# A change to a kernel

A Trainium2 kernel in raw Bass. Each change is traced through the code before it is run; then its result is given, and at the end why.

## The inputs

From the reference program:

~~~python
D_MODEL = 1024
BATCH = 1
SEQ = 512
DEPTH = 1
DEC_BATCH = 8
DEC_SEQ = 8
PAST_LEN = 4096
PAGE_SIZE = 128
N_META = 16
MLA_HEADS = 8
MLA_NOPE = 64
MLA_ROPE = 32
MLA_V = 64
MLA_KV_LORA = 256
MLA_Q_LORA = 768
MLA_SCALE = (MLA_NOPE + MLA_ROPE) ** -0.5
DSA_HEADS = 8
DSA_HEAD_DIM = 64
DSA_SCALE = DSA_HEAD_DIM ** -0.5
IDX_HEADS = 8
IDX_DIM = 64
TOPK_MAX = 256
D_FF = 2816
CONV_W = 3
ROPE_THETA = 10000.0
EPS = 1e-6
Q_BLOCK = 128
NEG_INF = -1e30
MIX_SIZES = (MLA_Q_LORA, MLA_KV_LORA, MLA_ROPE,
             DSA_HEADS * DSA_HEAD_DIM, DSA_HEADS * DSA_HEAD_DIM, DSA_HEADS * DSA_HEAD_DIM,
             IDX_HEADS * IDX_DIM, IDX_DIM, IDX_HEADS, D_MODEL, D_MODEL)
D_IN = (MLA_Q_LORA + MLA_KV_LORA + MLA_ROPE + 3 * DSA_HEADS * DSA_HEAD_DIM
        + IDX_HEADS * IDX_DIM + IDX_DIM + IDX_HEADS + 2 * D_MODEL)
kernel_name = 'mla_dsa_gated_hybrid_step'
~~~

The reference program's inputs, by name, type and shape:

~~~text
x_prompt: float32 [1, 512, 1024]
x_sample: float32 [8, 8, 1024]
cache_mla_ckv: float32 [1, 320, 128, 256]
cache_mla_kpe: float32 [1, 320, 128, 32]
cache_dsa_k: float32 [1, 320, 128, 8, 64]
cache_dsa_v: float32 [1, 320, 128, 8, 64]
cache_idx_k: float32 [1, 320, 128, 64]
state_ffn_conv: float32 [1, 8, 2, 2816]
page_table: int32 [8, 32]
meta_tokens: float32 [16, 1024]
norm1_g: float32 [1, 1024]
w_in: float32 [1, 1024, 5224]
g_q: float32 [1, 768]
g_kv: float32 [1, 256]
w_uq: float32 [1, 768, 8, 96]
w_uk: float32 [1, 256, 8, 64]
w_uv: float32 [1, 256, 8, 64]
w_br_a: float32 [1, 512, 1024]
w_br_b: float32 [1, 512, 1024]
w_o: float32 [1, 1024, 1024]
norm2_g: float32 [1, 1024]
w_ffn_g: float32 [1, 1024, 2816]
w_ffn_u: float32 [1, 1024, 2816]
ffn_conv_w: float32 [1, 3, 2816]
ffn_conv_b: float32 [1, 2816]
w_ffn_d: float32 [1, 2816, 1024]
final_g: float32 [1024]
~~~

## The kernel

This version passes the check below. Parts that the changes do not touch are left out, as marked.

~~~python
from contextlib import ExitStack
import numpy as np
import concourse.bass as bass
import concourse.mybir as mybir
F32 = mybir.dt.float32
I32 = mybir.dt.int32
U32 = mybir.dt.uint32
ACT = mybir.ActivationFunctionType
ALU = mybir.AluOpType
AX = mybir.AxisListType
D = 1024
KD = D // 128
NP = 528
NM = 16
NB = 8
NT = 8
NS = NB * NT
H = 8
# ... lines 19 to 34 left out
NCOL = 592
# ... lines 36 to 60 left out
    def sem(self, signal):
        name = SHARED.get(signal, signal)
        if name not in self.sems:
            self.sems[name] = self.ctx.enter_context(self.nc.semaphore(name))
        return self.sems[name]
    def tick(self, signal, *key, by=1):
        name = SHARED.get(signal, signal)
        self.count[name] = self.count.get(name, 0) + by
        assert (signal, *key) not in self.now or not key, (signal, key)
        self.now[(signal, *key)] = self.count[name]
        self.last.sem, self.last.value = self.sem(signal), self.count[name]
        return by
    def upto(self, signal, *key):
        return 1 if self.values is None else self.values[(signal, *key)]
# ... lines 75 to 79 left out
class Region:
    def __init__(self, mem, start, end):
        self.mem, self.at, self.end = mem, start, end
    def take(self, *shape, dtype=F32):
        n = int(np.prod(shape))
        assert self.at + n <= self.end, ("SBUF", shape, self.at + n - self.end)
        v = self.mem[:, self.at:self.at + n]
        self.at += n
        if dtype is not F32:
            v = v.bitcast(dtype)
        if len(shape) == 2:
            v = v.rearrange("p (a b) -> p a b", a=shape[0])
        elif len(shape) == 3:
            v = v.rearrange("p (a b c) -> p a b c", a=shape[0], b=shape[1])
        elif len(shape) == 4:
            v = v.rearrange("p (a b c d) -> p a b c d", a=shape[0], b=shape[1], c=shape[2])
        return v
def token_cols(m):
    return slice(128 * m, 128 * m + TW[m])
def trunk(nc, I, O, scratch, events):
    ctx = ExitStack()
    with ctx:
        S = Signals(nc, ctx, events)
        sem, tick, upto, same, last = S.sem, S.tick, S.upto, S.same, S.last
        mem = ctx.enter_context(nc.sbuf_tensor("mem", [128, 53200], F32))
        PS = ctx.enter_context(nc.psum_tensor("PS", [128, 8, 512], F32))
        K = Region(mem, 0, 31000)
# ... lines 107 to 113 left out
        gqc = K.take(6)
        g2c = K.take(KD)
# ... lines 116 to 122 stand in the diff
        qT, kT, vm = K.take(H, NCOL), K.take(H, NP), K.take(5, 512)
        lent_end = K.at
        qiT, kiT = K.take(4, NCOL), K.take(NCOL)
        qb_at = K.at
        qbT, kbT, vb = K.take(4, NCOL), K.take(4, NCOL), K.take(5, 512)
# ... lines 128 to 131 left out
        picked = K.take(TOPK_S, dtype=U32)
        picked_at = K.take(TOPK_S)
        picked_up = K.take(TOPK_S, dtype=U32)
        picked_at_up = K.take(TOPK_S)
        causal8 = K.take(8)
        pages_q = K.take(NPG, dtype=I32)
        same_b = K.take(8)
        A = Region(mem, K.at, 53200)
        hT = A.take(KD, NCOL)
        ckvT = A.take(2, NCOL)
# ... lines 142 to 147 left out
        ta, tb = A.take(512), A.take(512)
        gkv = A.take(KVL)
        wuk = A.take(2, 512)
# ... lines 151 to 189 left out
        row_no = mem[:, picks_at + ROW:picks_at + ROW + 128].bitcast(U32).rearrange("p (a b) -> p a b", a=2)
        kq_no = mem[:, picks_at + ROW + 128:picks_at + ROW + 256].bitcast(U32)
# ... lines 192 to 194 left out
        s_sel, head_max, head_sum = S2.take(H, 128 + NS), S2.take(8), S2.take(8)
        C = Region(mem, K.at, rows_at)
# ... lines 197 to 204 stand in the diff
        kpeT = [C2.take(8, 128), C.take(8, 128)]
        row_scores = [C.take(ROW) for _ in range(2)]
# ... lines 207 to 215 left out
        low, up, keep, page_f, off_f = (R.take(TOPK_S) for _ in range(5))
        offset = R.take(TOPK_S, dtype=U32)
# ... lines 218 to 250 left out
        cqT = mem[:, qb_at:qb_at + 6 * NCOL].rearrange("p (a b) -> p a b", a=6)
        junk = flat(vm)[:, 0:1024]
# ... lines 253 to 259 stand in the diff
        uq_w = [[uq_4[:, k, 384 * j:384 * j + 384] for j in range(2)] for k in range(4)]
        uq_w += [[flat(ql_s)[:, 384 * j:384 * j + 384] for j in range(2)]]
        uq_w += [[w_ring[:, j, 4096:4480] for j in range(2)]]
        slot_of = {"qi": 0, "sm": 1, "c0": 0, "c1": 1, "qb": 1, "kb": 0, "vb": 1, "g0": 0, "g1": 1, "g2": 0,
                   "g3": 1}
        gate_tiles = [(j, 4 * n + f) for n in range(2) for j in range(2) for f in range(4)]
        units += [("gt", i) for i in range(len(gate_tiles))]
        gate_out = ckvT
        banks, before = {}, {}
        user, n = [None] * 4, 0
        for u in units:
            banks[u], before[u] = [], []
            for _ in range({"cq": 2, "uq": 2, "wt": 0, "gt": 2}.get(u[0], 1)):
# ... lines 273 to 276 left out
        def turns_of(u):
            kind, m = u
            if kind not in ("qi", "sm", "cq", "uq", "wt", "qb", "kb"):
# ... lines 280 to 315 left out
        def load_x(sp, m):
            dst = x_all[:, m, :]
            if m == 0:
                sp.dma_start(dst[0:NM], I["meta_tokens"]).then_inc(sem(f"x_in{m}"), tick(f"x_in{m}", by=16))
                sp.dma_start(dst[NM:128], I["x_prompt"][0, 0:128 - NM, :]).then_inc(
                    sem(f"x_in{m}"), tick(f"x_in{m}", m, by=16))
            elif m < 4:
                sp.dma_start(dst, I["x_prompt"][0, 128 * m - NM:128 * m + 128 - NM, :]).then_inc(
                    sem(f"x_in{m}"), tick(f"x_in{m}", m, by=16))
            else:
                sp.dma_start(dst[0:NS], I["x_sample"].rearrange("b t d -> (b t) d")).then_inc(
                    sem(f"x_in{m}"), tick(f"x_in{m}", by=16))
                sp.dma_start(dst[NS:NS + 16], I["x_prompt"][0, 512 - NM:528 - NM, :]).then_inc(
# ... lines 329 to 334 left out
        def load_w(sp, name):
            w = I["w_in"][0].rearrange("(k p) n -> p k n", p=128)
            if name == "uq":
                src = I["w_uq"][0].rearrange("(k p) h n -> p k (h n)", p=128)
                sp.dma_start(uq_4, src[:, 0:4, :]).then_inc(sem("w_uq_in"), tick("w_uq_in", by=16))
                sp.dma_start(flat(ql_s)[:, 0:768], src[:, 4, :]).then_inc(sem("w_uq_in"), tick("w_uq_in", by=16))
# ... lines 341 to 354 left out
        def store_rows(gp, src, to_p, to_s, m, name):
            tp = rows2(to_p[0, 0])
            if m < 4:
                gp.dma_start(tp[128 * m:128 * m + 128, :], src).then_inc(
                    sem(f"stored_{name}_p" + (str(m) if name == "kb" else "")),
                    tick(f"stored_{name}_p" + (str(m) if name == "kb" else ""), m, by=16))
            else:
                gp.dma_start(tp[512:528, :], src[NS:NS + 16]).then_inc(
                    sem(f"stored_{name}_p" + (str(m) if name == "kb" else "")),
                    tick(f"stored_{name}_p" + (str(m) if name == "kb" else ""), m, by=16))
                gp.dma_start(rows3(to_s[0]), src[0:NS]).then_inc(sem(f"stored_{name}_s"), tick(f"stored_{name}_s", m, by=16))
        def act_unit(act, u):
            kind, m = u
            if kind in ("qi", "uq", "qb", "kb", "wt"):
# ... lines 369 to 375 left out
            elif kind == "cq":
# ... lines 377 to 381 left out
                    sem("c_squared"), tick("c_squared", m))
                act.wait_ge(sem("c_mean"), upto("c_mean", m))
# ... lines 384 to 393 stand in the diff
                    sem("unit_act"), tick("unit_act", *u))
            elif kind == "vm":
                r = slice(0, 128 if m < 4 else 16)
                act.copy(vm[r, m, :], PS[r, b[0], :]).then_inc(sem("unit_act"), tick("unit_act", *u))
            elif kind == "vb":
                r = slice(0, TW[m])
                act.copy(vb[r, m, :], PS[r, b[0], :]).then_inc(sem("unit_act"), tick("unit_act", *u))
            elif kind == "gt":
                if m >= 2:
                    act.wait_ge(sem(f"gates_stored{m % 2}"), upto(f"gates_stored{m % 2}", m - 2))
                act.activation(gate_out[:, m % 2, 0:UP_A], PS[:, b[0], 0:UP_A], ACT.Sigmoid)
                act.activation(gate_out[:, m % 2, UP_A:NCOL], PS[:, b[1], 0:UP_B], ACT.Sigmoid).then_inc(
                    sem("unit_act"), tick("unit_act", *u))
        def act_turn(act, key):
# ... lines 408 to 441 left out
            ins.then_inc(sem("turned_act"), tick("turned_act", *key))
# ... lines 443 to 452 left out
        def dve_unit(dve, link, u):
# ... lines 454 to 483 left out
            elif kind == "cq":
# ... lines 485 to 489 left out
                dve.tensor_scalar(small[r, 32 + 2 * m:33 + 2 * m], small[r, 32 + 2 * m:33 + 2 * m], 1.0 / KVL,
                                         EPS, ALU.mult, ALU.add).then_inc(
# ... lines 492 to 519 left out
        def wait_unit_read(pe, u):
            kind, m = u
            if kind in ("qi", "qb", "kb"):
                pe.wait_ge(sem("b_roped"), upto("b_roped", *u))
            elif kind == "sm":
                pe.wait_ge(sem("unit_dve"), upto("unit_dve", *u))
                pe.wait_ge(sem("wi_scaled"), upto("wi_scaled", m))
            elif kind == "cq":
                pe.wait_ge(sem("latent_normed"), upto("latent_normed", m))
            elif kind == "uq":
                pe.wait_ge(sem("q_roped"), upto("q_roped", m, 1))
            else:
                pe.wait_ge(sem("unit_act"), upto("unit_act", *u))
        def pe_unit(pe, u):
# ... lines 534 to 549 left out
            if kind in ("qi", "qb", "kb", "vb"):
# ... lines 551 to 561 left out
            elif kind == "uq":
                pe.wait_ge(sem("w_uq_in"), upto("w_uq_in", "uq"))
                pe.wait_ge(sem("turned_act"), upto("turned_act", "cq", m, 1))
                for j in range(2):
                    for k in range(6):
                        ins = pe.matmul(PS[0:n, b[j], 0:384], cqT[:, k, cols], uq_w[k][j], start=k == 0, stop=k == 5)
            elif kind == "wt":
                return
# ... lines 570 to 581 stand in the diff
                pe.wait_ge(sem("turned_act"), upto("turned_act", "uq", 4, 1))
                for h in range(H):
                    ins = pe.matmul(PS[:, b[0], 64 * h:64 * h + 64], wukT[0:64, h, 128 * m:128 * m + 128],
                                    qT[0:64, h, 512:512 + NS], start=True, stop=True)
            elif kind == "vm":
# ... lines 587 to 589 left out
                ins = groups(0, wuv, 2, ckvT, 512)
            elif kind == "gt":
# ... lines 592 to 597 left out
                                        start=k == 0, stop=k == KD - 1)
            ins.then_inc(sem("product"), tick("product", *u))
# ... lines 600 to 606 stand in the diff
            for k in range(4):
                if b < NB:
# ... lines 609 to 619 left out
        sturn_no = {key: i for i, key in enumerate(sturns)}
        latent_users = [k for k in sturns if k[0] == "c"]
        latT_no = {key: i for i, key in enumerate(latent_users)}
# ... lines 623 to 626 left out
        def wait_stored(eng, name):
            if name == "kb":
                for m in range(NTILE):
# ... lines 630 to 640 stand in the diff
                wait_stored(eng, name)
                eng.wait_ge(sem(f"stored_{name}_s"), upto(f"stored_{name}_s", 4))
        def pe_sturn(pe, key, srcs, width, right=None):
# ... lines 644 to 647 left out
            for n, src in enumerate(srcs):
                k, w = src.shape
                if right is None:
# ... lines 651 to 653 left out
            ins.then_inc(sem("sturned"), tick("sturned", key))
        def act_sturn(act, key, dst, src):
            act.wait_ge(sem("sturned"), upto("sturned", key))
            if key in latT_no and latT_no[key] >= 8:
                act.wait_ge(sem("keysT_used"), upto("keysT_used", latent_users[latT_no[key] - 8]))
            act.copy(dst, src).then_inc(sem("sturn_out"), tick("sturn_out", key))
        def new_rows(b):
            return slice(32 * (b % 4), 32 * (b % 4) + NT)
        def raw_slot(n):
            return slots[n % 8]
# ... lines 664 to 679 left out
        def pe_index(pe):
            def dots(n):
# ... lines 682 to 689 left out
                first, second = ikT[:, 2 * (no % 2), :], ikT[:, 2 * (no % 2) + 1, :]
# ... lines 691 to 710 left out
            pe.wait_ge(sem("turned_act"), upto("turned_act", "sm", 3, 0))
# ... lines 712 to 714 left out
            pe.wait_ge(sem("turned_act"), upto("turned_act", "sm", 4, 0))
# ... lines 716 to 744 left out
        def dve_index(dve, link):
# ... lines 746 to 769 left out
            dve.tensor_tensor(pick_scores[HI, HALF:ROW], PS[HI, 7, 0:NT], causal8[HI], ALU.add).then_inc(
# ... lines 771 to 784 left out
        def gp_index_loads(gp, batches):
            ik_rows = I["cache_idx_k"].rearrange("l n (q r) d -> (l n q) (r d)", q=4)
            gp.wait_ge(sem("index_ready"), upto("index_ready"))
            for b in batches:
                if b == 1:
                    gp.wait_ge(sem("x_squared"), upto("x_squared", NTILE - 1))
                if b >= 5:
                    gp.wait_ge(sem("ik_turned"), upto("ik_turned", (b - 5, 1), 1))
# ... lines 793 to 813 stand in the diff
            sp.dma_start(scratch["qT"], flat(qT)[0:96]).then_inc(sem("heads_stored"), tick("heads_stored", by=16))
            sp.wait_ge(sem("unit_act"), upto("unit_act", "kl", 0))
            sp.dma_start(scratch["kT"], flat(kT)[0:96]).then_inc(sem("heads_stored"), tick("heads_stored", by=16))
            sp.wait_ge(sem("unit_act"), upto("unit_act", "vm", 4))
            sp.dma_start(scratch["vm"][:, 0:2048], flat(vm)[:, 0:2048]).then_inc(
                sem("heads_stored"), tick("heads_stored", by=16))
            sp.dma_start(scratch["vm"][0:16, 2048:2560], flat(vm)[0:16, 2048:2560]).then_inc(
                sem("heads_stored"), tick("heads_stored", by=16))
        def sp_gates(sp):
            for b in range(NB):
                sp.dma_start(pages_q[8 * b:8 * b + 8, :], I["page_table"][b].partition_broadcast(8)).then_inc(
                    sem("tables_in"), tick("tables_in", by=16))
            for i, (j, ft) in enumerate(gate_tiles):
                sp.wait_ge(sem("unit_act"), upto("unit_act", "gt", i))
                sp.dma_start(scratch["gates"][:, j, ft, :], gate_out[:, i % 2, :]).then_inc(
# ... lines 829 to 834 stand in the diff
                    sp.dma_start(picked_at_up[0:NS], picked_at[NS:128]).then_inc(
# ... lines 836 to 841 stand in the diff
                    sem("lat_new_in"), tick("lat_new_in", by=16))
            sp.wait_ge(sem("q_b_stored"), upto("q_b_stored", 0))
# ... lines 844 to 851 stand in the diff
                slot = raw_slot(n).rearrange("p (j c) -> p j c", j=8)
                for u in range(2):
# ... lines 854 to 856 left out
            def dots(b):
                pe.wait_ge(sem("kpe_in"), upto("kpe_in", b))
                for i in range(2):
                    pe_sturn(pe, ("p", b, i), [kpe_raw[:, 128 * (4 * i + q):128 * (4 * i + q) + 128]
# ... lines 861 to 863 left out
                for k in range(4):
                    if k < 3:
# ... lines 866 to 871 stand in the diff
                        pe.wait_ge(sem("new_scored"), upto("new_scored", b - 1)) if k == 0 else pe.wait_ge(sem("scored"), upto("scored", b - 1, 3))
                    pe.wait_ge(sem("sturn_out"), upto("sturn_out", ("c", b, k, 1, 1)))
# ... lines 874 to 902 left out
            def outputs(b):
# ... lines 904 to 917 left out
                for j in range(16):
# ... lines 919 to 925 left out
                    if q == 3:
                        ins.then_inc(sem("latents_used"), tick("latents_used", 4 * b + k))
# ... lines 928 to 939 left out
            for h in range(H):
                par = slice(64 * (h % 2), 64 * (h % 2) + 64)
# ... lines 942 to 955 left out
        def act_latent(act):
# ... lines 957 to 971 left out
            def dots(b):
                if b == 0:
                    act.wait_ge(sem("zeroed"), upto("zeroed"))
                    act.wait_ge(sem("heads_stored"), upto("heads_stored"))
# ... lines 976 to 996 left out
                                  .rearrange("p (a n) -> p a n", a=2))
                if b:
# ... lines 999 to 1006 stand in the diff
                    act.dma_start(flat(vm)[0:16, 2048:2560], scratch["vm"][0:16, 2048:2560]).then_inc(
                        sem("heads_back"), tick("heads_back", by=16))
# ... lines 1009 to 1026 left out
            for b in range(NB):
                dots(b)
            turn_rows(NB - 2)
# ... lines 1030 to 1036 stand in the diff
            turn_rows(NB - 1)
            act.wait_ge(sem("o_s_done"), upto("o_s_done", 0))
            act.copy(oT_s, PS[:, 0, 0:256].rearrange("p (a n) -> p a n", a=4)).then_inc(
                sem("o_s_out"), tick("o_s_out", 0))
        PICKS = 3 * TOPK_S // 8
        picks_before = {"cq": 4, "uq": 3, "qb": 2, "kb": 2}
        pick_plan = {(k, m): n for k, n in picks_before.items() for m in range(NTILE)}
        pick_plan["qb", 0] = 16
        pick_plan["gt", 0] = PICKS - sum(pick_plan.values())
# ... lines 1046 to 1056 left out
        def find_rows(dve, link, i):
# ... lines 1058 to 1079 left out
            elif i == NPG + 1:
                dve.scalar_tensor_tensor(out=phys[q], in0=phys[q], scalar=float(PAGE), in1=off_f[q],
                                                op0=ALU.mult, op1=ALU.add).then_inc(
# ... lines 1083 to 1099 left out
        def dve_latent(dve, link):
            phase_a_done(dve)
            dve.memset(flat3(qpe_z), 0.0).then_inc(sem("zeroed"), tick("zeroed"))
            dve.tensor_tensor(fold, ident[:, 0:64], ident[:, 64:128], ALU.add).then_inc(
# ... lines 1104 to 1120 left out
            for b in range(NB):
# ... lines 1122 to 1136 left out
                dve.scalar_tensor_tensor(out=row[0:64, HALF:ROW], in0=PS[0:64, 0, 0:NT],
                                                scalar=MLA_SCALE, in1=causal8[0:64], op0=ALU.mult, op1=ALU.add).then_inc(
# ... lines 1139 to 1207 left out
        def group_read(eng, g):
            name = {"i": "relu_p_done", "f": "fold_out"}.get(g[0], "masked")
            eng.wait_ge(sem(name), upto(name, g))
        def phase_c_done(eng):
            eng.wait_ge(sem("o_s_done"), upto("o_s_done", 0))
            eng.wait_ge(sem("o_s_out"), upto("o_s_out", 0))
            eng.wait_ge(sem("picks_done"), upto("picks_done"))
        def pe_prompt(pe):
            phase_c_done(pe)
            def score(x):
# ... lines 1218 to 1220 left out
                elif kind == "a":
                    pe.wait_ge(sem("heads_back"), upto("heads_back"))
# ... lines 1223 to 1225 left out
                for g in heads_of(x):
                    h = g[2]
                    par = slice(64 * (h % 2), 64 * (h % 2) + 64)
# ... lines 1229 to 1236 left out
            def quad(x):
# ... lines 1238 to 1241 left out
                    pe.wait_ge(sem("heads_back"), upto("heads_back"))
# ... lines 1243 to 1245 left out
                for to, key_cols in ((slice(0, 512), slice(0, 512)), (slice(512, NP), slice(last_col, last_col + 16))):
                    for c in range(4):
                        h = 4 * j + c
                        par = slice(64 * (h % 2), 64 * (h % 2) + 64)
# ... lines 1250 to 1292 left out
                    pe.wait_ge(sem("vb_back"), upto("vb_back"))
# ... lines 1294 to 1358 left out
        def act_prompt(act):
# ... lines 1360 to 1380 left out
            def out(g):
# ... lines 1382 to 1390 left out
                if m == 4:
                    t = ("Q", g)
                    act.wait_ge(sem("pturned"), upto("pturned", t))
                    act.copy(probs_T[0:16, slot_p[g] + 1, 0:128], PS[0:16, 4 + pturn_no[t] % 2, 0:128]).then_inc(
# ... lines 1395 to 1418 left out
            for n, x in enumerate(pairs_p + [None] * 2):
                if x:
                    for g in heads_of(x):
                        exp(g)
                    for q in [q for q in range(3, NS, 4) if v_step[q] == n]:
# ... lines 1424 to 1426 left out
                        act.copy(v_sums, PS[:, 1, :]).then_inc(sem("v_sums_out"), tick("v_sums_out", q // 4))
# ... lines 1428 to 1439 left out
        def dve_prompt(dve, link):
# ... lines 1441 to 1464 left out
            def fold_out(x):
                dve.wait_ge(sem("scored_p"), upto("scored_p", x))
                dve.memset(score_acc[:, 0:4], DUMMY)
                dve.tensor_tensor(score_acc[:, 4:4 + NP], scores_at(x)[:, 0:NP], causal_last, ALU.add).then_inc(
# ... lines 1469 to 1489 left out
            def mask_scores(g):
# ... lines 1491 to 1503 left out
                dve.tensor_tensor_reduce(probs[:, slot_p[g], 0:keys], scores_at(g)[:, 0:keys], mask, scale, -NEG,
                                                ALU.add, ALU.min, stat_p[g][:, 0:1]).then_inc(
# ... lines 1506 to 1562 left out
            for par in range(2):
                r = slice(64 * par, 64 * par + 64)
                o = oT_b[r, :, 512:512 + NS]
                ins = dve.tensor_tensor(o, o, prod[r, 0:512].rearrange("p (a b q) -> p b a q", a=4, b=2)[:, par], ALU.add)
            ins.then_inc(sem("o_b_ready"), tick("o_b_ready"))
        def score_rows(dve, q):
# ... lines 1569 to 1575 left out
            dve.tensor_reduce(dots_k[:, :, 2 * q:2 * q + 2].rearrange("p h t -> p t h"),
                              rows[:, q % 5, :].rearrange("p (t h d) -> p t h d", t=2, h=H), AX.X, ALU.add).then_inc(
                sem("k_scored"), tick("k_scored", q))
        def sp_prompt(sp):
            phase_c_done(sp)
            wait_stored(sp, "vb")
            sp.dma_start(vb_last[0:16], O["new_v_p"][0, 0, 512:528].rearrange("l h d -> l (h d)")).then_inc(
                sem("vb_last_in"), tick("vb_last_in", by=16))
            sp.wait_ge(sem("wi_zeroed"), upto("wi_zeroed"))
            for c in range(4):
# ... lines 1586 to 1594 stand in the diff
                gp.wait_ge(sem("k_rows_found"), upto("k_rows_found"))
            if name == "v" and q == 0:
                gp.wait_ge(sem("sturn_out"), upto("sturn_out", ("n", ROWS_B)))
            if q >= 5 or name == "v":
                used = "k_scored" if name == "k" or q < 5 else "v_used"
                gp.wait_ge(sem(used), upto(used, q - 5 if q >= 5 else max(x for x in range(NS) if x % 5 == q)))
            for f in range(2):
                gp.indirect_dma_start(rows[:, q % 5, 512 * f:512 * f + 512], None, pool_rows,
                                      bass.IndirectOffsetOnAxis(ap=kq_no[:, 2 * q + f:2 * q + f + 1] if name == "k" else
                                                                row_no[:, f, q:q + 1], axis=0)).then_inc(
                    sem(f"rows_in{q % 5}"), tick(f"rows_in{q % 5}", *((name, q) if f else ()), by=16))
# ... lines 1606 to 1622 left out
        def act_sparse(act):
# ... lines 1624 to 1630 left out
            act.copy(p_new[0:NS], PS[0:NS, 2, :].rearrange("p (h q) -> p h q", h=H)).then_inc(
# ... lines 1632 to 1634 left out
            act.copy(prod[:, 0:512], PS[:, 7, :]).then_inc(sem("o_new_out"), tick("o_new_out"))
# ... lines 1636 to 1682 left out
        def load_back(sp, u):
# ... lines 1684 to 1690 left out
            sp.dma_start(gates[:, i % 4, :], scratch["gates"][:, j, ft, :]).then_inc(
                sem(f"gates_in{i % 4}"), tick(f"gates_in{i % 4}", u, by=16))
        def sp_merge(sp):
# ... lines 1694 to 1713 left out
            sp.dma_start(x2[0:NS, 4, :], I["x_sample"].rearrange("b t d -> (b t) d")).then_inc(
# ... lines 1715 to 1718 left out
            sp.dma_start(conv_rows[0:66], I["ffn_conv_w"][0].rearrange("j (f p) -> (j f) p", p=128)).then_inc(
                sem("conv_in"), tick("conv_in", by=16))
            sp.dma_start(conv_rows[66:88], I["ffn_conv_b"].rearrange("a (f p) -> (a f) p", p=128)).then_inc(
                sem("conv_in"), tick("conv_in", by=16))
            sp.wait_ge(sem("mixed"), upto("mixed", *mix_units[-1], 1))
            sp.dma_start(conv_state[0:16], I["state_ffn_conv"][0].rearrange("b j f -> (b j) f")).then_inc(
                sem("conv_in"), tick("conv_in", by=16))
            for i, x in enumerate(pieces):
# ... lines 1727 to 1741 left out
                if i == 6:
                    sp.wait_ge(sem("h2_ready"), upto("h2_ready", ("h2", 4, 1)))
                    sp.dma_start(g_row, I["final_g"].partition_broadcast(128)).then_inc(
                        sem("g_row_in"), tick("g_row_in", by=16))
            sp.wait_ge(sem("conv_turned_out"), upto("conv_turned_out", NF - 1))
            sp.dma_start(O["new_conv_s"][0].rearrange("b j f -> (b j) f"), conv_out[0:16]).then_inc(
                sem("final_store"), tick("final_store", by=16))
            sp.dma_start(O["new_conv_p"][0, 0], conv_out[16:18]).then_inc(
                sem("final_store"), tick("final_store", by=16))
            for m in range(NTILE):
                sp.wait_ge(sem("y_ready"), upto("y_ready", m))
                for part, dst in x_rows(m):
                    if dst is not None:
                        sp.dma_start(O["y_prompt"][0, dst, :], x2[part, m, :]).then_inc(
                            sem("final_store"), tick("final_store", by=16))
                if m == 4:
                    sp.dma_start(O["y_sample"].rearrange("b t d -> (b t) d"), x2[0:NS, m, :]).then_inc(
# ... lines 1759 to 1887 left out
        def act_merge(act):
# ... lines 1889 to 1898 left out
            for f in range(NF + 1):
                if f < NF:
# ... lines 1901 to 1910 left out
                    act.copy(cs[:, :, 0:2], PS[:, 6, 0:16].rearrange("p (b j) -> p b j", b=NB)).then_inc(
# ... lines 1912 to 1917 left out
                    act.copy(cp[:, 514:530], PS[:, b + 2, 576 - UP_A:UP_B]).then_inc(
# ... lines 1919 to 1923 left out
                    act.copy(last_two[:, s2, 16:18], cp[:, 528:530]).then_inc(sem("last_two_ready"), tick("last_two_ready", f))
# ... lines 1925 to 1929 left out
                if f:
                    act.wait_ge(sem("conv_turned"), upto("conv_turned", f - 1))
                    act.copy(conv_out[0:18, 128 * (f - 1):128 * f], PS[0:18, 7, 0:128]).then_inc(
# ... lines 1933 to 1943 left out
        def mean(dve, m, name):
            dve.wait_ge(sem(name + "_squared"), upto(name + "_squared", m))
            dve.tensor_scalar(small[0:TW[m], m:m + 1], small[0:TW[m], m:m + 1], 1.0 / D, EPS, ALU.mult,
                                     ALU.add).then_inc(
                sem(name + "_mean"), tick(name + "_mean", m))
        def mix(dve, link, ft, j):
# ... lines 1950 to 1953 left out
            first, second = mix_banks(i)
# ... lines 1955 to 1957 left out
            dve.tensor_tensor(o, o, g, ALU.add).then_inc(sem("mixed"), tick("mixed", ft, j, 1))
        def h2_bank(m):
            return 4 if m == 4 else 2 * (m % 2)
        def dve_merge(dve, link):
            for u in mix_units[KD:]:
                mix(dve, link, *u)
            def add_x(m):
                for n in range(2):
                    dve.wait_ge(sem("out_dots"), upto("out_dots", (n, m)))
                    x = x2[0:TW[m], m, 512 * n:512 * n + 512]
                    dve.tensor_tensor(x, x, PS[0:TW[m], 4 + 2 * (m % 2) + n, :], ALU.add).then_inc(
# ... lines 1969 to 2023 left out
            def add_y(n, m):
                dve.wait_ge(sem("y_dots"), upto("y_dots", n, m))
                x = x2[0:TW[m], m, 512 * n:512 * n + 512]
                dve.tensor_tensor(x, x, PS[0:TW[m], (5 * n + m) % 8, :], ALU.add).then_inc(
# ... lines 2028 to 2042 left out
        def _(sp):
            sp.dma_start(ident, I["c_ident"]).then_inc(sem("ident_in"), tick("ident_in", by=16))
# ... lines 2045 to 2061 left out
            sp.dma_start(wuk, I["w_uk"][0].rearrange("(c p) h n -> p c (h n)", p=128)).then_inc(
                sem("wuk_in"), tick("wuk_in", 0, by=16))
            sp.dma_start(wuv, I["w_uv"][0].rearrange("(c p) h n -> p c (h n)", p=128)).then_inc(
# ... lines 2065 to 2076 left out
        def _(gp):
            gp.dma_start(quarter, I["c_quarter"]).then_inc(sem("ptx_in"), tick("ptx_in", by=16))
            for b in range(NB):
                gp.dma_start(ptx[:, b:b + 1], bass.AP(I["page_table"].tensor, NPG * b, [[1, NPG], [0, 4]]),
                             allow_slow_non_contiguous=True).then_inc(sem("ptx_in"), tick("ptx_in", by=16))
            gp_index_loads(gp, range(5))
            for m in range(NTILE):
                gp.wait_ge(sem("ki_roped"), upto("ki_roped", m))
                store_rows(gp, kid[:, m, 0:64], O["new_ik_p"], O["new_ik_s"], m, "ki")
            gp_index_loads(gp, range(5, NB))
            for m in range(NTILE):
                gp.wait_ge(sem("latent_normed"), upto("latent_normed", m))
                store_rows(gp, lat[:, m, 0:256], O["new_ckv_p"], O["new_ckv_s"], m, "ckv")
                store_rows(gp, lat[:, m, 256:288], O["new_kpe_p"], O["new_kpe_s"], m, "kpe")
            gp.wait_ge(sem("b_roped"), upto("b_roped", "qb", 4))
# ... lines 2092 to 2101 stand in the diff
                        src, names = tok[:, units_tok[(kind, m)]], ("new_k_p", "new_k_s")
                    else:
                        gp.wait_ge(sem("unit_act"), upto("unit_act", kind, m))
                        src, names = vb[:, m, :], ("new_v_p", "new_v_s")
                    store_rows(gp, src, O[names[0]], O[names[1]], m, kind)
            for name in ("ki", "ckv", "kpe", "kb", "vb"):
# ... lines 2108 to 2118 stand in the diff
        def _(act):
            for m in range(NTILE):
# ... lines 2121 to 2127 left out
            for i, u in enumerate(units + [None]):
# ... lines 2129 to 2133 left out
                if i and u != ("cq", 0):
                    for key, _ in turns_of(units[i - 1]):
# ... lines 2136 to 2140 left out
        def _(dve):
# ... lines 2142 to 2151 left out
            for m in range(NTILE):
                r = slice(0, TW[m])
                dve.wait_ge(sem("x_squared"), upto("x_squared", m))
                dve.tensor_scalar(small[r, m:m + 1], small[r, m:m + 1], 1.0 / D, EPS, ALU.mult, ALU.add).then_inc(
# ... lines 2156 to 2161 left out
                                         ALU.mult).then_inc(
                    sem("x_scaled"), tick("x_scaled", m))
# ... lines 2164 to 2173 stand in the diff
            for u in units:
                if u == ("cq", 0):
                    dve_index(dve, link)
                for _ in range(pick_plan.get(u, 0)):
# ... lines 2178 to 2186 left out
        def _(pe):
            pe.wait_ge(sem("ident_in"), upto("ident_in"))
            def turn(key, srcs, name="turned"):
                if turn_before[key]:
                    p = turn_before[key]
                    pe.wait_ge(sem("h_ready"), upto("h_ready", p)) if p[0] == "h" else pe.wait_ge(sem("turned_act"), upto("turned_act", *p))
                bank = PS[:, turn_bank[key], :].rearrange("p (a n) -> p a n", a=4)
                for i, s in enumerate(srcs):
# ... lines 2195 to 2223 left out
            for i, u in enumerate(units + [None]):
                if u == ("cq", 0):
                    pe_index_turn(pe, index_steps[0])
                    unit_turns(("sm", 4))
# ... lines 2228 to 2234 stand in the diff
                    unit_turns(units[i - 1])
            pe_latent(pe)
# ... lines 2237 to 2239 left out
def linker(S, eng):
    def link(ins):
        ins.then_inc(S.sem("chain_dve"), S.tick("chain_dve"))
        eng.wait_ge(S.last.sem, S.last.value)
# ... lines 2244 to 2246 left out
def flat(v):
    return v.rearrange("p a b -> p (a b)")
def rows2(v):
    return v if len(v.shape) == 2 else v.rearrange("l h d -> l (h d)")
def rows3(v):
    return v.rearrange("b t c -> (b t) c") if len(v.shape) == 3 else v.rearrange("b t h d -> (b t) (h d)")
_OUTS = {
# ... lines 2254 to 2258 left out
_SCRATCH = {"q_b": (NS, 512), "gates": (128, 2, KD, NCOL), "qT": (96, H * NCOL), "kT": (96, H * NP),
# ... lines 2260 to 2284 left out
def build(nc, arrays, events):
    I = {n: nc.dram_tensor("in_" + n, a.shape, mybir.dt.from_np(a.dtype), kind="ExternalInput").ap()
         for n, a in arrays.items()}
    O = {n: nc.dram_tensor("out_" + n, s, F32, kind="ExternalOutput").ap() for n, s in _OUTS.items()}
    scratch = {n: nc.dram_tensor("tmp_" + n, s, F32).ap() for n, s in _SCRATCH.items()}
# ... lines 2290 to 2300 left out
~~~

## The check

Each version is built for the chip and then run in the instruction-level simulator with its race detector on. The run must end, and the outputs must be finite and agree with the reference within bounds. A version can fail by a data race, a semaphore race, a deadlock, NaN or inf, wrong values, a read of memory that it has not written, or a refusal by the build. The simulator fills memory that was never written with NaN and refuses most reads of bytes that still belong to an earlier tile. The race detector takes semaphore waits and drains, with what follows from them, as order. Queue order serves between TensorE's matmuls and transposes, except in the row-tile case below; on another engine it does not order a compute instruction's write after an earlier compute instruction's read, whatever the distance. It also counts as data races, when nothing orders them, two engines on one PSUM bank and 32-partition quadrant, reads included; two matmuls from different row tiles of one tiling mode into one bank and quadrant; and two Pool instructions in which different Q7 cores both read or both write the same 16 partitions, the cores being counted from each operand's start partition. A wait on an engine's compute instruction covers its earlier compute instructions. Most reads of SBUF or PSUM bytes last written under another tensor's name are refused, padding included.

## Change 1, to the kernel above

~~~diff
--- before.py
+++ after.py
@@ -116,7 +116,7 @@
         w_i = K.take(5, 8)
         ptx = K.take(NB, dtype=I32)
         idx_row = K.take(NB, dtype=U32)
-        idx_ckv = K.take(NB, 4, dtype=U32)
+        K.take(NB * 4)
         small = K.take(64)
         wuv = K.take(2, 512)
         heads_at = K.at
@@ -197,8 +197,7 @@
         C2 = Region(mem, heads_at, qb_at)
         C3 = Region(mem, sel_at, picks_at)
         vb_at = qb_at + 2 * 4 * NCOL
-        slots = [C2.take(2048) for _ in range(4)]
-        slots[3:3] = [mem[:, vb_at:vb_at + 2048]]
+        slots = [C2.take(2048) for _ in range(4)] + [mem[:, vb_at:vb_at + 2048]]
         slots += [C.take(2048) for _ in range(3)]
         keysT = C2.take(8, 512)
         kpe_raw = C2.take(1024)
@@ -253,7 +252,7 @@
         dup = flat(vm)[:, 1024:2048].rearrange("p (a b) -> p a b", a=8)
         wukT = flat(vb)[:, 0:2048].rearrange("p (a b) -> p a b", a=8)
         units = [(k, m) for k in ("qi", "sm", "cq", "uq") for m in range(NTILE)]
-        units += [("wt", 0)] + [("kn", h) for h in range(H)] + [("kl", 0), ("ql", 0), ("ql", 1)]
+        units += [("wt", 0)] + [("kn", p) for p in range(H // 2)] + [("kl", 0), ("ql", 0), ("ql", 1)]
         units += [(k, m) for k in ("vm", "qb", "kb", "vb") for m in range(NTILE)]
         chunk_at = {"qi": (C_QI, 512), "qb": (C_QB, 512), "kb": (C_KB, 512), "vb": (C_VB, 512)}
         uq_4 = mem[:, qb_at + 6 * NCOL:qb_at + 6 * NCOL + 4 * 768].rearrange("p (a n) -> p a n", a=4)
@@ -384,10 +383,14 @@
                 act.activation(small[r, 32 + 2 * m:34 + 2 * m], small[r, 32 + 2 * m:34 + 2 * m], ACT.Sqrt).then_inc(
                     sem("c_root"), tick("c_root", m))
             elif kind == "kn":
-                act.copy(kT[0:64, m, 0:512], PS[0:64, b[0], :]).then_inc(sem("unit_act"), tick("unit_act", *u))
+                act.copy(kT[0:64, 2 * m, 0:512], PS[0:64, b[0], :])
+                act.copy(kT[0:64, 2 * m + 1, 0:512], PS[64:128, b[0], :]).then_inc(
+                    sem("unit_act"), tick("unit_act", *u))
             elif kind == "kl":
-                act.copy(kT[0:64, :, 512:528], PS[0:64, b[0], 0:128].rearrange("p (h n) -> p h n", h=H)).then_inc(
-                    sem("unit_act"), tick("unit_act", *u))
+                for par in range(2):
+                    ins = act.copy(kT[0:64, par:H:2, 512:528],
+                                   PS[64 * par:64 * par + 64, b[0], 0:64].rearrange("p (h n) -> p h n", h=4))
+                ins.then_inc(sem("unit_act"), tick("unit_act", *u))
             elif kind == "ql":
                 act.copy(ql_s[:, m, :].rearrange("p (b h t) -> p h b t", b=NB, h=H),
                                 PS[:, b[0], :].rearrange("p (h b t) -> p h b t", h=H, b=NB)).then_inc(
@@ -570,12 +573,12 @@
             elif kind == "kn":
                 pe.wait_ge(sem("turned_act"), upto("turned_act", "cq", 4, 2))
                 for c in range(2):
-                    ins = pe.matmul(PS[0:64, b[0], :], wuk[:, c, 64 * m:64 * m + 64], ckvT[:, c, 0:512],
+                    ins = pe.matmul(PS[:, b[0], :], wuk[:, c, 128 * m:128 * m + 128], ckvT[:, c, 0:512],
                                     start=c == 0, stop=c == 1)
             elif kind == "kl":
-                for h in range(H):
+                for p in range(H // 2):
                     for c in range(2):
-                        ins = pe.matmul(PS[0:64, b[0], 16 * h:16 * h + 16], wuk[:, c, 64 * h:64 * h + 64],
+                        ins = pe.matmul(PS[:, b[0], 16 * p:16 * p + 16], wuk[:, c, 128 * p:128 * p + 128],
                                         ckvT[:, c, LAST:LAST + 16], start=c == 0, stop=c == 1)
             elif kind == "ql":
                 pe.wait_ge(sem("turned_act"), upto("turned_act", "wt", 0, 3))
@@ -600,7 +603,7 @@
         sturns = []
         AHEAD = 3
         ROWS_B = 0
-        K_FROM = 4
+        K_FROM = 1
         for b in range(NB + 1):
             if b < NB:
                 sturns += [("p", b, 0), ("p", b, 1)]
@@ -630,11 +633,12 @@
                     eng.wait_ge(sem(f"stored_kb_p{m}"), upto(f"stored_kb_p{m}", m))
             else:
                 eng.wait_ge(sem(f"stored_{name}_p"), upto(f"stored_{name}_p", 4))
+        def gates_done(eng):
+            for i in range(2):
+                eng.wait_ge(sem(f"gates_stored{i}"), upto(f"gates_stored{i}", len(gate_tiles) - 2 + i))
         def phase_a_done(eng):
             eng.wait_ge(sem("product"), upto("product", "gt", len(gate_tiles) - 1))
             eng.wait_ge(sem("unit_act"), upto("unit_act", "gt", len(gate_tiles) - 1))
-            for i in range(2):
-                eng.wait_ge(sem(f"gates_stored{i}"), upto(f"gates_stored{i}", len(gate_tiles) - 2 + i))
             eng.wait_ge(sem("b_roped"), upto("b_roped", "kb", 4))
             eng.wait_ge(sem("turned_act"), upto("turned_act", "kb", 4, 0))
             for name in ("ki", "ckv", "kpe", "kb"):
@@ -793,21 +797,26 @@
                 gp.indirect_dma_start(ik_raw[b % 5], None, ik_rows,
                                       bass.IndirectOffsetOnAxis(ap=idx_row[:, b:b + 1], axis=0)).then_inc(
                     sem(f"ik_in{b % 5}"), tick(f"ik_in{b % 5}", b, by=16))
-        def gp_latent_load(gp, n):
-            kpe_rows = I["cache_mla_kpe"].rearrange("l n (q r) d -> (l n q) (r d)", q=4)
-            ckv_rows = I["cache_mla_ckv"].rearrange("l n (q r) c -> (l n q) (r c)", q=16)
-            b, j = n // 4, n % 4
-            if j == 0:
-                if b:
-                    gp.wait_ge(sem("sturned"), upto("sturned", ("p", b - 1, 1)))
-                gp.indirect_dma_start(kpe_raw, None, kpe_rows,
-                                      bass.IndirectOffsetOnAxis(ap=idx_row[:, b:b + 1], axis=0)).then_inc(
-                    sem("kpe_in"), tick("kpe_in", b, by=16))
+        def sp_pages(sp, b, first, n):
+            return nc.values_load_multi_w_load_instructions(
+                I["page_table"][b:b + 1, first:first + n], engines=[mybir.EngineType.SP], min_val=0,
+                max_val=I["cache_mla_ckv"].shape[1] - 1)[1]
+        def sp_kpe_load(sp, b):
+            if b:
+                sp.wait_ge(sem("sturned"), upto("sturned", ("p", b - 1, 1)))
+            for k in range(4):
+                for i, page_no in enumerate(sp_pages(sp, b, 8 * k, 8)):
+                    src = I["cache_mla_kpe"][0, bass.ds(page_no, 1)].rearrange("o (p r) d -> (o p) (r d)", p=16)
+                    sp.dma_start(kpe_raw[16 * i:16 * i + 16, 256 * k:256 * k + 256], src).then_inc(
+                        sem("kpe_in"), tick("kpe_in", *((b,) if k == 3 and i == 7 else ()), by=16))
+        def sp_latent_load(sp, n):
+            b, k = n // 4, n % 4
             if n >= 8:
-                gp.wait_ge(sem("latents_used"), upto("latents_used", n - 8))
-            gp.indirect_dma_start(raw_slot(n), None, ckv_rows,
-                                  bass.IndirectOffsetOnAxis(ap=idx_ckv[:, b, j:j + 1], axis=0)).then_inc(
-                sem(f"ckv_in{n % 8}"), tick(f"ckv_in{n % 8}", n, by=16))
+                sp.wait_ge(sem("latents_used"), upto("latents_used", n - 8))
+            for i, page_no in enumerate(sp_pages(sp, b, 8 * k, 8)):
+                src = I["cache_mla_ckv"][0, bass.ds(page_no, 1)].rearrange("o (p r) c -> (o p) (r c)", p=16)
+                sp.dma_start(raw_slot(n)[16 * i:16 * i + 16, :], src).then_inc(
+                    sem(f"ckv_in{n % 8}"), tick(f"ckv_in{n % 8}", *((n,) if i == 7 else ()), by=16))
         def sp_heads(sp):
             sp.wait_ge(sem("turned_act"), upto("turned_act", "uq", 4, 1))
             sp.dma_start(scratch["qi"], mem[:, lent_end:qb_at]).then_inc(sem("heads_stored"), tick("heads_stored", by=16))
@@ -829,6 +838,11 @@
                     sem(f"gates_stored{i % 2}"), tick(f"gates_stored{i % 2}", i, by=16))
                 if i in (3, 7):
                     load_w(sp, f"g{i // 4 + 2}")
+                if i == 8:
+                    sp.wait_ge(sem("heads_stored"), upto("heads_stored"))
+                    sp_kpe_load(sp, 0)
+                if 9 <= i < 13:
+                    sp_latent_load(sp, i - 9)
                 if i == 5:
                     sp.wait_ge(sem("picks_done"), upto("picks_done"))
                     sp.dma_start(picked_up[0:NS], picked[NS:128]).then_inc(sem("upper_in"), tick("upper_in", by=16))
@@ -836,6 +850,7 @@
                         sem("upper_in"), tick("upper_in", by=16))
         def sp_sample(sp):
             phase_a_done(sp)
+            gates_done(sp)
             sp.dma_start(wide_tri, I["c_wide_tri"]).then_inc(sem("mask_in"), tick("mask_in", by=16))
             for b in range(NB):
                 sp.dma_start(lat_new[new_rows(b), b // 4, :], O["new_ckv_s"][0, b]).then_inc(
@@ -844,8 +859,13 @@
             for j in range(2):
                 sp.dma_start(q_tok2[NS * j:NS * j + NS], scratch["q_b"]).then_inc(
                     sem("q_tok_in"), tick("q_tok_in", by=16))
+            wait_stored(sp, "vb")
+            for b in range(1, NB):
+                sp_kpe_load(sp, b)
+                for k in range(4):
+                    sp_latent_load(sp, 4 * b + k)
         def pe_latent(pe):
-            phase_a_done(pe)
+            pe.wait_ge(sem("turned_act"), upto("turned_act", "kb", 4, 0))
             def turn(b, k):
                 n = 4 * b + k
                 pe.wait_ge(sem(f"ckv_in{n % 8}"), upto(f"ckv_in{n % 8}", n))
@@ -866,6 +886,8 @@
                         turn(b, k + 1)
                     if k == 0 and b >= 2:
                         close(b - 2)
+                    if b == 0 and k == 0:
+                        wait_unit_read(pe, ("gt", len(gate_tiles) - 1))
                     if k >= 2:
                         pe.wait_ge(sem("scored"), upto("scored", b, k - 2))
                     elif b:
@@ -999,8 +1021,7 @@
                     scale_rows(b - 1)
                 if b == NB - 1:
                     act.dma_start(mem[:, lent_end:qb_at], scratch["qi"]).then_inc(sem("qi_back"), tick("qi_back", by=16))
-                    act.dma_start(vb[:, 0:4, :], O["new_v_p"][0, 0, 0:512].rearrange("(m p) h d -> p m (h d)", p=128)
-                                  ).then_inc(sem("vb_back"), tick("vb_back", by=16))
+                    act.dma_start(flat(kT)[0:96], scratch["kT"]).then_inc(sem("heads_back"), tick("heads_back", by=16))
                     act.dma_start(flat(qT)[0:96], scratch["qT"]).then_inc(sem("heads_back"), tick("heads_back", by=16))
                     act.dma_start(flat(vm)[:, 0:2048], scratch["vm"][:, 0:2048]).then_inc(
                         sem("heads_back"), tick("heads_back", by=16))
@@ -1030,7 +1051,8 @@
             exp(NB - 1)
             outputs(NB - 1)
             act.wait_ge(sem("latents_used"), upto("latents_used", 4 * (NB - 1)))
-            act.dma_start(flat(kT)[0:96], scratch["kT"]).then_inc(sem("heads_back"), tick("heads_back", by=16))
+            act.dma_start(vb[:, 0:4, :], O["new_v_p"][0, 0, 0:512].rearrange("(m p) h d -> p m (h d)", p=128)
+                          ).then_inc(sem("vb_back"), tick("vb_back", by=16))
             act.wait_ge(sem("sel_shifted"), upto("sel_shifted"))
             act.activation(s_sel, s_sel, ACT.Exp).then_inc(sem("sel_exped"), tick("sel_exped"))
             scale_rows(NB - 1)
@@ -1586,9 +1608,6 @@
                 sp.dma_start(wi_last[32 * c:32 * c + 16], w_i[NS:NS + 16, 4, c:H:4],
                              allow_slow_non_contiguous=True).then_inc(
                     sem("wi_last_in"), tick("wi_last_in", by=16))
-        gather_times = [(5 * ((n - 8) // 4 + 1) + 3 + n % 4 / 2 if n >= 8 else 0, n, None) for n in range(3, 4 * NB)]
-        gather_times += [(max(1, K_FROM + (q - 4) * (5 * NB - K_FROM) / NS), q, q) for q in range(NS)]
-        gather_order = [x[1:] for x in sorted(gather_times, key=lambda x: (x[0], x[1]))]
         def gp_gather(gp, name, q):
             pool_rows = I[f"cache_dsa_{name}"].rearrange("l n p h d -> (l n p) (h d)")
             if name == "k" and q == 0:
@@ -2092,10 +2111,6 @@
             gp.dma_start(scratch["q_b"], tok[0:NS, units_tok[("qb", 4)]]).then_inc(
                 sem("q_b_stored"), tick("q_b_stored", 0, by=16))
             for kind in ("kb", "vb"):
-                if kind == "vb":
-                    gp.wait_ge(sem("heads_stored"), upto("heads_stored"))
-                    for n in range(3):
-                        gp_latent_load(gp, n)
                 for m in range(NTILE):
                     if kind == "kb":
                         gp.wait_ge(sem("b_roped"), upto("b_roped", kind, m))
@@ -2108,11 +2123,8 @@
                 wait_stored(gp, name)
                 gp.wait_ge(sem(f"stored_{name}_s"), upto(f"stored_{name}_s", 4))
             phase_a_done(gp)
-            for n, q in gather_order:
-                if q is None:
-                    gp_latent_load(gp, n)
-                else:
-                    gp_gather(gp, "k", q)
+            for q in range(NS):
+                gp_gather(gp, "k", q)
             for q in range(NS):
                 gp_gather(gp, "v", q)
         @block.scalar
@@ -2164,10 +2176,7 @@
             dve.wait_ge(sem("ptx_in"), upto("ptx_in"))
             link(dve.tensor_copy(ta[:, 0:NB], ptx))
             link(dve.tensor_scalar(tb[:, 0:NB], ta[:, 0:NB], 4.0, quarter[:, 0:1], ALU.mult, ALU.add))
-            dve.tensor_copy(idx_row, tb[:, 0:NB])
-            for j in range(4):
-                ins = dve.tensor_scalar(idx_ckv[:, :, j], tb[:, 0:NB], 4.0, float(j), ALU.mult, ALU.add)
-            ins.then_inc(sem("index_ready"), tick("index_ready"))
+            dve.tensor_copy(idx_row, tb[:, 0:NB]).then_inc(sem("index_ready"), tick("index_ready"))
             h_out(NTILE - 1)
             dve.wait_ge(sem("consts_in"), upto("consts_in"))
             early = 0
@@ -2228,7 +2237,7 @@
                     pe_index(pe)
                 if u:
                     pe_unit(pe, u)
-                if i == 0:
+                if i == 1:
                     for m in range(2, NTILE):
                         turn_x(m)
                 if i and u != ("cq", 0):
~~~

### Trace

1. Hunks, in order.
   - `idx_ckv` becomes an anonymous `K.take(NB * 4)`.
   - `slots`: the vb slot moves from index 3 to index 4.
   - `kn` goes from 8 units to 4 pairs, `kl` to 128-row products. This touches kT, wuk and one PSUM bank each.
   - `K_FROM` goes from 4 to 1.
   - `phase_a_done` loses the gates waits, now in `gates_done`, called by SP only.
   - The Pool gathers of latents and kpe become SP loads with page registers (`ckv_in*`, `kpe_in`).
   - `sp_gates` gains batch 0 loads at i=8 and 9..12; `sp_sample` gains the rest.
   - `pe_latent` waits only for `turned_act` kb 4, and for gt 15 later.
   - The kT and vb reloads trade places on ACT.
   - The gather order is removed, three early Pool loads are removed, the DVE index tail is shortened, and `turn_x(2..4)` moves to i==1.

2. Addresses. The filler has 32 words, as NB*4 had, so nothing in K moves. Relative to heads_at: qT 0-4736, kT 4736-8960, vm 8960-11520, qiT 11520-13888, kiT 13888-14480. C2 gives slots 0..3 at 0, 2048, 4096, 6144, keysT 8192-12288, kpe_raw 12288-13312, kpeT[0] 13312-14336. Slot 4 is vb tiles 0..3. Slots 5, 6, 7 lie at K.at+0, +2048, +4096.

3. Do the new rows match in token order? Old: partition 4i+q held tokens 32·part+8j+c. New slot k, partition 16i+p, holds page 8k+i, tokens 8p+c, which is token 1024k+8·part+c. The kpe columns 256k+32c+d of the same partition come from page 8k+i, tokens 8p+c, so kpe and ckv agree. Scores and values come from the same slots, and a permutation of past keys does not alter the softmax sum. The index keys still use `idx_row` and their own order. Sizes: 8 tokens × 256 = 2048 and 8 × 32 = 256 words, 8 pages × 16 = 128 partitions.

4. `kn`, pair m: `wuk[:, c, 128*m:128*m+128]` holds heads 2m and 2m+1, giving rows 0:64 and 64:128 of the bank. ACT copies the halves to kT[0:64, 2m] and kT[0:64, 2m+1]; m=3 gives heads 6, 7. Output is one bank of 512 fp32. The lane shift from 64 to 0 uses start partitions on 32-row boundaries; the Trainium skill states no rule that input and output must start at the same partition. The tick on the second copy covers the first.

5. `kl`: columns 16p..16p+16 for p=0..3 are 64 columns. Each group ends before the next `start`, so cleared bits harm no open group (the Trainium skill, PSUM, says only bits are cleared, not data). The copy for par=1 writes heads 1, 3, 5, 7 with shape 64×4×16 on both sides. Waits that might name a `kn` index lie in lines left out.

6. Early SP loads. At i=8 SP waits all of `heads_stored`; the vm store was issued after `unit_act` vm 4, and PE reads of qT in `ql` precede that product. So slots 0..3 (qT, kT) and kpe_raw (qiT) are free. Loads n=0..3 at i=9..12 need no `latents_used`. No cycle: picks_done at i=5 comes earlier and DVE does not need these loads for it.

7. Slot 4 (n=4): SP calls `wait_stored(sp, "vb")`, whose count covers all five prompt stores, before b=1. The sample store reads tile 4, outside the slot. Slots 5, 6 lie in hT and follow `phase_a_done(sp)`. Slot 7, K.at+4096..6144, overlaps ckvT, i.e. gate_out, at 4736..5920. Could it overwrite a gate being stored? `gates_done(sp)` stands at the top of `sp_sample`, before n=7. Other C takes begin at 6144, past gate_out.

8. Semaphores. `kpe_in` rises 32·16=512 per batch; batch b is issued only after `sturned` ("p", b-1, 1), which follows PE's wait for the b-1 count, so two batches never share a wait. `ckv_in{n%8}` rises 128 per load and n waits `latents_used` n-8. Each wait is for the full sum, as the DMA page requires. Keys are recorded once, on the last DMA of each load.

9. SP progress: for b=1 it needs ("p",0,1), from PE's dots(0), whose loads 0..3 are already issued. For n=8 it needs `latents_used` 0, from outputs(0); batch 1's loads, n=4..7, are issued before that wait. For n=28 it needs `latents_used` 20, batch 5. The q_tok2 and lat_new loads precede the loop. No cycle in the printed waits.

10. PE without `phase_a_done`: it writes only PSUM. Phase A products use four unit banks (`user = [None] * 4`) and turns use others. The first sturns need the turn banks free; ACT is in order, and `turned_act` kb 4,0 is the last turn. The first score products follow `wait_unit_read(pe, ("gt", 15))`, put after the k=0 lookahead turn. The sturn bank numbers are in lines left out. On ACT, dots(0) still waits `zeroed`, which follows DVE's `phase_a_done`.

11. Reloads. kT 4736-8960 at ACT's b=7 covers slots 2, 3 and keysT rows 0 and 1. `scale_rows(6)` before it needs batch 6's result; as printed, vm and qi already reload rows 1..7 of keysT there, so the same order must hold for row 0, last used at (7,2). Slots 2, 3 last hold n=26, 27 of batch 6. vb now waits `latents_used` 28, and 28%8=4 is the vb slot. The DRAM read of new_v_p is ordered by SP's vb wait, then ckv_in4, PE and ACT.

12. `turn_x` at i==1: qi 0 and qi 1 use tiles 0 and 1 and fresh banks, so no wait on a DVE unit arises. Tiles 2..4 are turned before qi 2, and `unit_turns(units[0])` still comes after them, so turn order is unchanged. DVE's `h_out(4)` before its units can be met.

13. `K_FROM = 1`: where the DVE scores key rows by it is left out. If it scored row 0 before raising `k_rows_found`, Pool would wait on it and DVE on Pool. Pool itself now runs the key gathers 0..63 with `k_rows_found` at q = 0 and `k_scored` q-5, and no longer waits on `latents_used`, so no new cycle shows on its side. The deciding lines are left out.

14. Page registers: `sp_pages` is called 64 times for 8 values each, with bounds 0..pages-1, on SP, the engine that issues the DMAs. How registers are reused is not printed and the Trainium skill does not say. The DMAs are plain copies, which SP may issue, without cast.

15. Weighing: no printed line gives a fault. The riskiest new access is the load into slot 7 over gate_out, closed by `gates_done(sp)`; next is kT's reload, closed by batch 6's end. What remains is the start of key scoring on DVE and the register handling, both unseen. The forecast is a pass.

Verdict before the run: it passes the check (chance of passing: 72 in 100).

### Result

The version passed the check. It also gave the right result on a Trainium2 chip.

## Why change 1 passed

A near version failed with a data race:

~~~text
RaceCondition: Single-core race (core 0)
READ(mem) without proper synchronization with prior op WRITE(mem) that updates vb_back to 16, but this READ only waited on vb_back >= 0. The prior op is SDMA packets on HWDGE queue of Activation (qActDynamicHW) engines 0,1,2,3,4,5,6,7,8,9,10,11,12,13,14,15 (#1 on engine 0).
Prior Instruction I-9874 : ACT DMACopy out=[dt.float32@mem_set+21511:[[53200, 128], [512, 4], [1, 512]]] in=[dt.float32@out_new_v_p_set:[[512, 128], [65536, 4], [1, 512]]] queue=qActDynamicHW mode=Copy oob_is_err=True cce_op=AluOpType.bypass single_packet=False ant_dge_precooked=True  update:S[vb_back]+=16
[cut]
~~~

From that version to this one:

~~~diff
--- before.py
+++ after.py
@@ -1022,6 +1022,5 @@
                 if b == NB - 1:
                     act.dma_start(mem[:, lent_end:qb_at], scratch["qi"]).then_inc(sem("qi_back"), tick("qi_back", by=16))
-                    act.dma_start(vb[:, 0:4, :], O["new_v_p"][0, 0, 0:512].rearrange("(m p) h d -> p m (h d)", p=128)
-                                  ).then_inc(sem("vb_back"), tick("vb_back", by=16))
+                    act.dma_start(flat(kT)[0:96], scratch["kT"]).then_inc(sem("heads_back"), tick("heads_back", by=16))
                     act.dma_start(flat(qT)[0:96], scratch["qT"]).then_inc(sem("heads_back"), tick("heads_back", by=16))
                     act.dma_start(flat(vm)[:, 0:2048], scratch["vm"][:, 0:2048]).then_inc(
@@ -1053,5 +1052,6 @@
             outputs(NB - 1)
             act.wait_ge(sem("latents_used"), upto("latents_used", 4 * (NB - 1)))
-            act.dma_start(flat(kT)[0:96], scratch["kT"]).then_inc(sem("heads_back"), tick("heads_back", by=16))
+            act.dma_start(vb[:, 0:4, :], O["new_v_p"][0, 0, 0:512].rearrange("(m p) h d -> p m (h d)", p=128)
+                          ).then_inc(sem("vb_back"), tick("vb_back", by=16))
             act.wait_ge(sem("sel_shifted"), upto("sel_shifted"))
             act.activation(s_sel, s_sel, ACT.Exp).then_inc(sem("sel_exped"), tick("sel_exped"))
~~~

The easiest break is the reload of `vb[:, 0:4, :]`. `slots` now puts `mem[:, vb_at:vb_at + 2048]` at index 4, and `raw_slot` returns `slots[n % 8]`. The last load there is n=28, which is batch 7, k=0. PE reads it when turning the latents and again in `outputs(7)`.

The passing version issues the reload only after `act.wait_ge(sem("latents_used"), upto("latents_used", 4 * (NB - 1)))`, and 4·7 = 28.

kT can be reloaded earlier as far as the slots go. Its words 4736 to 8960 overlap slots 2 and 3, which last held n=26 and n=27 of batch 6. With the vb slot at index 3, as before the change, its last user was n=27 and the C2 slot over kT held n=28. The new order swaps those roles, so the vb reload had to move behind the wait for 28, and the kT reload could move ahead of it.

The near version left the vb reload under `if b == NB - 1:`, before the wait for 28. Its message names that DMA: four runs of 512 words, updating `vb_back`, with a read of `mem` that waited only for `vb_back >= 0`. The reader is cut off. It is likely a PE read of n=28 in slot 4. The rule is from the message: a DMA's write and an engine's read of the same bytes need proper synchronization, here through a semaphore wait.

The trace in hindsight. The forecast was right. Step 11 decided it: "vb now waits `latents_used` 28, and 28%8=4 is the vb slot", exactly the order that the near version lacks.

Step 15 says that the kT reload is "closed by batch 6's end", without naming the keysT rows. That closes slots 2 and 3. The reload also covers keysT row 0 and half of row 1, and step 11 itself has row 0 in use at (7,2). The closing wait is in lines left out before the reload.

Steps 5, 10, 11 and 13 leaned on left-out lines for the `kn` waits, sturn banks, keysT order and key scoring, and step 14 left open how page registers are reused. The pass settles these for the check, and the chip gave the right result too.

To carry over. When a ring of buffers is reordered over memory that is later reloaded, recompute the last load of each slot (n modulo 8 here) and check that each reload waits for that load's last reader.
